# A change to a kernel

A Trainium2 kernel in Tile for eight cores. Each change is traced through the code before it is run; then its result is given, and at the end why.

## The inputs

From the reference program:

~~~python
D_MODEL = 1024
BATCH = 1
SEQ = 1024
DEPTH = 1
D_MIX = D_MODEL
W_A = D_MIX // 2
HA_HEAD_DIM = 128
HA_HEADS = W_A // HA_HEAD_DIM
W_B = D_MIX - W_A
HB_HEAD_DIM = 64
HB_HEADS = W_B // HB_HEAD_DIM
HGRN_CHUNK = 64
DECAY_LORA = max(32, int(round(1.8 * W_B ** 0.5 / 32)) * 32)
AAA_LORA = max(32, int(round(1.8 * W_B ** 0.5 / 32)) * 32)
GATE_LORA = max(32, int(round(0.6 * W_B ** 0.8 / 32)) * 32)
N_HGRN_COLS = 4 * W_A
N_RWKV_COLS = 3 * W_B + DECAY_LORA + AAA_LORA + GATE_LORA
D_IN_PROJ = N_HGRN_COLS + N_RWKV_COLS
D_FF = ((8 * D_MODEL // 3 + 255) // 256) * 256
NORM_EPS = 1e-6
RWKV_GN_EPS = 64e-5
L2_EPS = 1e-12
kernel_name = 'hybrid_hgrn2_rwkv7_macaron'
_first_inputs = setup_float32
~~~

The reference program's inputs, by name, type and shape, before any split over the cores:

~~~text
x: bfloat16 [1, 1024, 1024]
ffn1_norm: bfloat16 [1, 1024]
ffn1_w_gate: bfloat16 [1, 1024, 2816]
ffn1_w_up: bfloat16 [1, 1024, 2816]
ffn1_w_down: bfloat16 [1, 2816, 1024]
mix_norm: bfloat16 [1, 1024]
w_in: bfloat16 [1, 1024, 3744]
hgrn_lb_logits: bfloat16 [2, 512]
hgrn_out_norm: bfloat16 [1, 512]
rwkv_shift_mu: bfloat16 [1, 1696]
rwkv_w0: bfloat16 [1, 512]
rwkv_w2: bfloat16 [1, 32, 512]
rwkv_a0: bfloat16 [1, 512]
rwkv_a2: bfloat16 [1, 32, 512]
rwkv_g2: bfloat16 [1, 96, 512]
rwkv_k_k: bfloat16 [1, 512]
rwkv_k_a: bfloat16 [1, 512]
rwkv_r_k: bfloat16 [1, 8, 64]
rwkv_gn_w: bfloat16 [1, 512]
rwkv_gn_b: bfloat16 [1, 512]
w_out: bfloat16 [1, 1024, 1024]
ffn2_norm: bfloat16 [1, 1024]
ffn2_w_gate: bfloat16 [1, 1024, 2816]
ffn2_w_up: bfloat16 [1, 1024, 2816]
ffn2_w_down: bfloat16 [1, 2816, 1024]
final_norm: bfloat16 [1024]
~~~

## The kernel

This version passes the check below. Parts that the changes do not touch are left out, as marked.

~~~python
from contextlib import ExitStack
import ml_dtypes
import numpy as np
import concourse.bass as bass
import concourse.tile as tile
from concourse import mybir
_N_CORES = 8
C3 = ("core_a", "core_b", "hbm")
BF = mybir.dt.bfloat16
F32 = mybir.dt.float32
AF = mybir.ActivationFunctionType
OP = mybir.AluOpType
G8 = [list(range(8))]
EM05 = 0.6065306597126334
def input_shard_spec() -> dict[str, tuple]:
    return {
        "x": (None, C3, None),
        "ffn1_w_gate": (None, None, C3),
        "ffn1_w_up": (None, None, C3),
        "ffn1_w_down": (None, C3, None),
        "hgrn_lb_logits": (None, ("core_a", "core_b")),
        "rwkv_w0": (None, C3),
# ... lines 23 to 45 left out
def kernel(tc: tile.TileContext, ins: dict, outs: list) -> None:
    nc = tc.nc
    V, S, P, T = nc.vector, nc.scalar, nc.gpsimd, nc.tensor
    out = outs[0]
    def bc(ap, axis, n):
        a = ap.unsqueeze(axis)
        sh = list(a.shape)
        sh[axis] = n
        return a.to_broadcast(sh)
# ... lines 55 to 60 left out
    ):
        def bank():
            return pp.tile([128, 512], F32, name="b", tag="b", bufs=4)
        def hbank():
            return pp.tile([128, 512], F32, name="h", tag="h", bufs=2)
        def anybank(i):
            return hbank() if i % 3 == 2 else bank()
        tab_np = _tables()
        NT = tab_np.shape[1]
        tab = W.tile([128, NT], BF, name="tab")
# ... lines 71 to 74 left out
        mlT = [tab[:, 256 + 64 * k: 320 + 64 * k] for k in range(6)]
        msc = tab[:, 640:896]
        prow = W.tile([12, 128], BF, name="prow")
        nrow = W.tile([28, 128], BF, name="nrow")
        V.memset(prow[:], 0.0)
        w2f = W.tile([128, 128], BF, name="w2f")
        a2f = W.tile([128, 128], BF, name="a2f")
        P.memset(w2f[:], 0.0)
        P.memset(a2f[:], 0.0)
        def nrow_dma(eng, i, nm):
            eng.dma_start(out=nrow[8 * i:min(8 * i + 8, 28), :], in_=ins[nm].rearrange("o (k p) -> (o k) p", p=128))
        nrow_dma(nc.scalar, 0, "ffn1_norm")
        gcol = W.tile([128, 28], F32, name="gcol")
        nh = W.tile([128, 8], F32, name="nh")
        V.memset(nh[:], -0.5)
        x1 = W.tile([128, 1024], F32, name="x1")
        hall = W.tile([128, 8, 1032], BF, name="hall", tag="hall")
        P.memset(hall[:, :, 0:8], 0.0)
        hown = W.tile([128, 8, 136], BF, name="hown")
        wi_q = W.tile([128, 8, 128], BF, name="wi_q", tag="wi_q")
        wi_f = W.tile([128, 8, 128], BF, name="wi_f", tag="wi_f")
        wvi = W.tile([128, 8, 128], BF, name="wvi")
        wvm = W.tile([128, 8, 64], BF, name="wvm")
        muv = W.tile([128, 64], BF, name="muv")
        omv = W.tile([128, 64], F32, name="omv")
        wi_r = W.tile([128, 8, 64], BF, name="wi_r")
        wi_k = W.tile([128, 8, 64], BF, name="wi_k")
        wi_lo = W.tile([128, 8, 64], BF, name="wi_lo")
        wi_gl = W.tile([128, 8, 96], BF, name="wi_gl")
        g2 = W.tile([96, 512], BF, name="g2")
        wg2 = W.tile([128, 8, 2816], BF, name="wg2")
        wu2 = W.tile([128, 3, 2816], BF, name="wu2")
        oall = W.tile([128, 8, 128], BF, name="oall")
        orc = W.tile([128, 8, 128], BF, name="orc")
        ga = W.tile([128, 512], BF, name="ga")
        gb = W.tile([128, 512], BF, name="gb")
        small = W.tile([128, 64], F32, name="small")
        prm = W.tile([128, 24], F32, name="prm")
        rkb = W.tile([128, 1], BF, name="rkb")
        gnw = W.tile([128, 64], BF, name="gnw")
        gnb = W.tile([128, 64], BF, name="gnb")
        def rstd_of(dst, ss, n, scale, eps, scr):
            V.tensor_scalar(out=scr, in0=ss, scalar1=scale, scalar2=eps, op0=OP.mult, op1=OP.add)
            P.tensor_tensor(out=dst, in0=scr, in1=nh[:, 0:n], op=OP.pow)
        epc = W.tile([128, 4], F32, name="epc")
        for i, v in enumerate((1e-6, 64e-5, 1e-30, -0.6931471805599453)):
            V.memset(epc[:, i:i + 1], v)
        EPS = {1e-6: 0, 64e-5: 1}
        def rstd_act(dst, ss, scale, scr, eps=1e-6, after=None):
            with ExitStack() as es:
                if after is not None:
                    es.enter_context(tc.issue_after(after.ins))
                S.activation(out=scr, in_=ss, func=AF.Ln, scale=scale, bias=epc[:, EPS[eps]:EPS[eps] + 1])
                S.activation(out=dst, in_=scr, func=AF.Exp, scale=-0.5)
# ... lines 129 to 132 left out
        def wsl(c0, n, pid=None, step=0):
            a = ins["w_in"].rearrange("o (k p) n -> p (o k) n", p=128)
            if pid is None:
                return a[:, :, c0:c0 + n]
            return a[:, :, bass.ds(c0 + pid * step, n)]
        with tc.sbuf_pool(name="P1", bufs=1) as A:
            wg1 = A.tile([128, 8, 352], BF, name="wg1")
            wu1 = A.tile([128, 8, 352], BF, name="wu1")
            wd1 = A.tile([128, 3, 1024], BF, name="wd1")
            xo = A.tile([128, 1024], BF, name="xo")
# ... lines 143 to 147 left out
            wi_ga = A.tile([128, 8, 512], BF, name="wi_ga")
            wdr = ins["ffn1_w_down"]
            def load(dst, src):
                corner = dst[0:1, 0, 0:1] if len(dst.shape) == 3 else dst[0:1, 0:1]
                V.memset(corner, 0.0)
                nc.sync.dma_start(out=dst, in_=src)
            def prefetch(step):
                if step == 0:
                    load(wd1[:, 0:2, :], wdr[0, 0:256, :].rearrange("(k p) n -> p k n", p=128))
                    load(wd1[0:96, 2, :], wdr[0, 256:352, :])
                    load(wi_ga[:], wsl(1536, 512))
                elif step == 1:
                    load(wi_k[:], wsl(2560, 64, pid_s, 64))
                    load(wi_r[:], wsl(2048, 64, pid_s, 64))
                    load(wvi[:, :, 0:64], wsl(3072, 64, pid_s, 64))
                    load(wi_lo[:], wsl(3584, 64))
                    load(wi_f[:], wsl(512, 128, pid_s // 2, 128))
                    load(wi_q[:], wsl(0, 128, pid_s // 2, 128))
                    load(wvi[:, :, 64:128], wsl(1024, 64, pid_s, 64))
                    load(wi_gl[:], wsl(3648, 96))
                    load(g2[:], ins["rwkv_g2"][0])
                elif step < 4:
                    q = step - 2
                    load(wg2[:, 2 * q:2 * q + 2, :], wg2r[:, 2 * q:2 * q + 2, :])
                elif step == 6:
                    for q in (2, 3):
                        load(wg2[:, 2 * q:2 * q + 2, :], wg2r[:, 2 * q:2 * q + 2, :])
                    load(wu2[:, 0:2, :], wu2r[:, 0:2, :])
                    load(wu2[:, 2, :], wu2r[:, 2, :])
            aT = A.tile([128, 3, 1024], BF, name="aT")
            dg = A.tile([128, 128], BF, name="dg")
            def gather(src, gcol0):
                with tc.collective(replica_groups=G8, shared_outs=[hall[:]], sems=2) as cc:
                    for hh in range(2):
                        ps = bank()
                        for k4 in range(4):
                            kd = 4 * hh + k4
                            T.matmul(ps[:, k4 * 128:(k4 + 1) * 128], src[:, kd * 128:(kd + 1) * 128], dg[:], start=True, stop=True)
                        ks = slice(4 * hh, 4 * hh + 4)
                        V.tensor_tensor(out=hown[:, ks, 8:136], in0=ps[:].rearrange("p (k t) -> p k t", k=4), in1=bc(gcol[:, gcol0 + 4 * hh:gcol0 + 4 + 4 * hh], 2, 128), op=OP.mult)
                        inc = cc.remote_dma_broadcast_einops(hall[:, ks, 8:1032], hown[:, ks, 8:136], remote_sem=cc.sems[hh], repeat="R P K F -> S P K (R F)")
                        cc.wait_inc(cc.sems[hh], inc, acquire=[hall[:, ks, :]])
            S.preload_act_table_set("natural_log_exp_and_others")
            jk = A.tile([128, 1024], BF, name="jk", tag="jk", bufs=2)
# ... lines 192 to 218 left out
            def gu(ps, w, m, h, kds):
                mm = 128 if m < 2 else 96
                for kd in kds:
                    T.matmul(ps[0:mm, :], w[:, kd, m * 128:m * 128 + mm], hall[:, kd, 8 + h * 512:520 + h * 512], start=(kd == 0), stop=(kd == 7))
            def glu(pg, pu, m, h):
                mm = 128 if m < 2 else 96
                sg = A.tile([128, 512], BF, name="sg", tag="sg", bufs=2)
                si = S.activation(out=sg[0:mm, :], in_=pg[0:mm, :], func=AF.Silu)
                gi = V.tensor_tensor(out=aT[0:mm, m, h * 512:(h + 1) * 512], in0=sg[0:mm, :], in1=pu[0:mm, :], op=OP.mult)
                with tc.issue_after(gi.ins):
                    prefetch(3 * h + m)
# ... lines 230 to 241 left out
            part = A.tile([128, 8, 1024], BF, name="part")
            recv = A.tile([128, 8, 1024], BF, name="recv")
# ... lines 244 to 262 left out
            P.tensor_tensor(out=wvm[:], in0=wvi[:, :, 0:64], in1=bc(muv[:], 1, 8), op=OP.mult)
            P.tensor_tensor(out=wvi[:, :, 0:64], in0=wvi[:, :, 0:64], in1=bc(omv[:], 1, 8), op=OP.mult)
            PIECES = ((0, 512), (512, 256), (768, 256))
            ci = 0
            with tc.collective(replica_groups=G8, shared_outs=[recv[:]], sems=3) as cc:
                for pi, (c0, n) in enumerate(PIECES):
                    per = 512 // n
                    for t2 in range(8 // per):
                        ps = anybank(t2)
                        for u in range(per):
                            tt = per * t2 + u
                            for m in range(3):
                                mm = 128 if m < 2 else 96
                                T.matmul(ps[:, u * n:(u + 1) * n], aT[0:mm, m, tt * 128:(tt + 1) * 128], wd1[0:mm, m, c0:c0 + n], start=(m == 0), stop=(m == 2))
                        dst = part[:, per * t2:per * t2 + per, c0:c0 + n]
                        src = ps[:].rearrange("p (u n) -> p u n", u=per)
                        if t2 % 2 == 0:
                            S.copy(dst, src)
                        else:
                            V.tensor_copy(dst, src)
                    inc = cc.remote_dma_broadcast_einops(recv[:, :, c0:c0 + n], part[:, :, c0:c0 + n], remote_sem=cc.sems[pi], rearrange="R P S F -> S P R F")
                    cc.wait_inc(cc.sems[pi], inc, acquire=[recv[:, :, c0:c0 + n]])
            x1b = A.tile([128, 1024], BF, name="x1b")
            for pi, (c0, n) in enumerate(PIECES):
                cs = slice(c0, c0 + n)
                ps = bank()
                for r in range(8):
                    T.matmul(ps[:, 0:n], ident, recv[:, r, cs], start=(r == 0), stop=(r == 7))
                V.scalar_tensor_tensor(out=x1[:, cs], in0=ps[:, 0:n], scalar=0.5, in1=xo[:, cs], op0=OP.mult, op1=OP.add)
                jk = A.tile([128, 1024], BF, name="jk", tag="jk", bufs=2)
# ... lines 293 to 298 left out
            ps = bank()
            for kd in range(8):
                T.matmul(ps[:], hown[:, kd, 8:136], wi_ga[:, kd, :], start=(kd == 0), stop=(kd == 7))
            tga = A.tile([128, 512], F32, name="tga")
            S.activation(out=tga[:], in_=ps[:], func=AF.Tanh, scale=0.5)
            V.scalar_tensor_tensor(out=tga[:], in0=tga[:], scalar=1.0, in1=ps[:], op0=OP.add, op1=OP.mult)
            V.tensor_scalar(out=ga[:], in0=tga[:], scalar1=0.5, scalar2=None, op0=OP.mult)
        with tc.sbuf_pool(name="M", bufs=1, reuse_waits="tile") as M:
            etag = {"lox": "e0", "rn": "e0", "lw": "e1", "cP": "e2", "DI": "e2", "eX": "eX2", "oa": "ysb", "osq": "yt"}
            flat = lambda t: t[:].rearrange("p j t -> p (j t)")
            def e32(nm, shape=(8, 64)):
                return M.tile([128] + list(shape), F32, name=nm, tag=etag.get(nm, nm))
            def b1(nm):
                return M.tile([128, 8, 64], BF, name=nm, tag=nm)
            def b2(nm, tag=None, bufs=1):
                return M.tile([128, 8, 128], BF, name=nm, tag=tag or nm, bufs=bufs)
            def behind(*insts):
                st = ExitStack()
                for i in insts:
                    st.enter_context(tc.issue_after(i.ins))
                return st
            def psl(p):
                return slice(64 * p, 64 * p + 64)
            rmask = M.tile([128, 16, 64], BF, name="rmask", tag="rmask")
            P.memset(rmask[:], 1.0)
            P.memset(rmask[:, :, 0:1], 0.0)
            id64 = M.tile([128, 64], F32, name="id64")
            id64b = M.tile([128, 64], BF, name="id64b")
# ... lines 327 to 329 left out
            SC = M.tile([128, 8, 4, 64], BF, name="SC", tag="SC")
            GS = [slice(0, 4), slice(4, 8)]
            lastps = [None]
            def proj_shift(wt, halves=range(2), after=None):
                res = []
                for half in halves:
                    ps = bank()
                    o = ps[:, 0:260].rearrange("q (j t) -> q j t", j=4)
                    res.append(o)
                    for halo in range(2):
                        for kd in range(8):
                            for p in range(2):
                                if not halo:
                                    mov = hall[:, kd, 8 + 512 * half:520 + 512 * half].rearrange("q (j t) -> q j t", j=4)[:, :, psl(p)]
                                    dst = o[psl(p), :, 1:65]
                                else:
                                    st = 7 + 512 * half + 64 * p
                                    mov = hall[:, kd, st:st + 3 * 128 + 1:128].unsqueeze(2)
                                    dst = o[psl(p), :, 0:1]
                                with behind(*([after] if after is not None else [])):
                                    lastps[0] = T.matmul(dst, wt[:, kd, :], mov, start=(kd == 0), stop=(kd == 7), skip_group_check=True)
                return res
            def mix(pss, c, dst):
                om = 15 if c == 8 else 12 + c
                tmp = M.tile([128, 8, 64], F32, name="mixt", tag="mixt", bufs=2)
                for half in range(2):
                    o = pss[half]
                    hs = slice(4 * half, 4 * half + 4)
                    S.activation(out=tmp[:, hs, :], in_=o[:, :, 1:65], func=AF.Copy, scale=prm[:, om:om + 1])
                    V.scalar_tensor_tensor(out=dst[:, hs, :], in0=o[:, :, 0:64], scalar=prm[:, c:c + 1], in1=tmp[:, hs, :], op0=OP.mult, op1=OP.add)
            kx, rx = e32("kx"), e32("rx")
            lob, lot = b1("lob"), b1("lot")
            lox = e32("lox")
            mix(proj_shift(wi_lo), 8, lox)
            S.activation(out=lot[:], in_=lox[:], func=AF.Tanh)
            li = V.tensor_copy(lob[:], lox[:])
            with tc.issue_after(li.ins):
                prefetch(6)
            mix(proj_shift(wi_k), 1, kx)
            pz, pa = bank(), bank()
            T.matmul(pz[:], w2f[:], flat(lot), start=True, stop=True)
            pam = T.matmul(pa[:], a2f[:], flat(lob), start=True, stop=True)
            lw, asig = e32("lw"), e32("asig")
            S.activation(out=flat(lw), in_=pz[:], func=AF.Tanh, scale=0.5, bias=prm[:, 16:17])
            S.activation(out=flat(asig), in_=pa[:], func=AF.Tanh, scale=0.5, bias=prm[:, 17:18])
            kkr = e32("kkr")
            V.tensor_scalar(out=flat(kkr), in0=flat(kx), scalar1=prm[:, 5:6], scalar2=None, op0=OP.mult)
            sq = M.tile([128, 512], BF, name="sq", tag="sq")
            S.activation(out=sq[:], in_=flat(kx), func=AF.Square, scale=prm[:, 5:6])
            pre = tc.keep_in_program_order(S.preload_act_table_set("natural_log_exp_and_others"))
            V.tensor_scalar(out=flat(lw), in0=flat(lw), scalar1=1.0, scalar2=-0.5 * EM05, op0=OP.add, op1=OP.mult)
            cP = e32("cP")
            V.tensor_tensor_scan(out=flat(cP), data0=rmask[:, 0:8].rearrange("p j t -> p (j t)"), data1=flat(lw), initial=0.0, op0=OP.mult, op1=OP.add)
            eP, eN, eX, eC = e32("eP"), e32("eN"), e32("eX"), e32("eC")
            V.tensor_tensor(out=flat(eX), in0=flat(cP), in1=flat(lw), op=OP.subtract)
            pr_r = proj_shift(wi_r, (0,), pam)
            pss = bank()
            with behind(lastps[0]):
                ssm = T.matmul(pss[:], onesbd, sq[:], start=True, stop=True)
            pr_r += proj_shift(wi_r, (1,), ssm)
            ar = lastps[0]
            rn = e32("rn")
            with behind(pre):
                S.activation(out=flat(rn), in_=pss[:], func=AF.Ln, bias=epc[:, 2:3])
                S.activation(out=flat(rn), in_=flat(rn), func=AF.Exp, scale=-0.5)
                S.activation(out=flat(eN), in_=flat(cP), func=AF.Exp, scale=-1.0)
                S.activation(out=flat(eX), in_=flat(eX), func=AF.Exp)
                S.activation(out=flat(eP), in_=flat(cP), func=AF.Exp)
                V.tensor_tensor(out=eC[:], in0=bc(cP[:, :, 63], 2, 64), in1=cP[:], op=OP.subtract)
                elast = S.activation(out=flat(eC), in_=flat(eC), func=AF.Exp, bias=epc[:, 3:4])
            mix(pr_r, 0, rx)
            bt = e32("bt")
            AR = M.tile([128, 8, 2, 64], BF, name="AR", tag="AR")
            bh, kh, bp, kp, rk2 = (b1(n) for n in ("bh", "kh", "bp", "kp", "rk2"))
            for gs in GS:
                V.scalar_tensor_tensor(out=kkr[:, gs], in0=rn[:, gs], scalar=1e12, in1=kkr[:, gs], op0=OP.min, op1=OP.mult)
                V.scalar_tensor_tensor(out=AR[:, gs, 0, :], in0=kkr[:, gs], scalar=-1.0, in1=eX[:, gs], op0=OP.mult, op1=OP.mult)
                V.scalar_tensor_tensor(out=bt[:, gs], in0=asig[:, gs], scalar=1.0, in1=kkr[:, gs], op0=OP.add, op1=OP.mult)
                V.scalar_tensor_tensor(out=bh[:, gs], in0=bt[:, gs], scalar=0.5, in1=eN[:, gs], op0=OP.mult, op1=OP.mult)
            DI = e32("DI")
            P.tensor_tensor(out=DI[:], in0=bc(id64[:], 1, 8), in1=bc(eP[:, :, 63], 2, 64), op=OP.mult)
            msc4 = msc.rearrange("p (m t) -> p m t", m=4)
            lastmm = [None]
            def mmc(stat, mov, js, n=64):
                ps = bank()
                for p in range(2):
                    sl = psl(p)
                    for q, j in enumerate(js):
                        lastmm[0] = T.matmul(ps[sl, q * n:(q + 1) * n], stat(sl, j), mov(sl, j), start=True, stop=True, skip_group_check=True)
                return ps[:, 0:n * len(js)].rearrange("p (j t) -> p j t", t=n)
            GJ = (range(0, 4), range(4, 8))
            J8 = range(8)
            def scores_rb():
                ps = mmc(lambda sl, j: bh[sl, j, :], lambda sl, j: AR[sl, j, 1, :], J8)
                V.tensor_tensor(out=SC[:, :, 1, :], in0=ps, in1=bc(msc4[:, 1], 1, 8), op=OP.mult)
            def scores_k(g):
                ps = mmc(lambda sl, j: kh[sl, j, :], lambda sl, j: AR[sl, j].rearrange("p a t -> p (a t)"), GJ[g], 128)
                V.tensor_tensor(out=SC[:, GS[g], 2:4, :], in0=ps.rearrange("p j (m t) -> p j m t", m=2), in1=bc(msc4[:, 2:4], 1, 4), op=OP.mult)
            def tokmaj(src, dst):
                S.copy(dst, mmc(src, lambda sl, j: id64b[sl, :], J8))
            def sq64(nm, tag=None, bufs=1):
                return M.tile([128, 8, 64], BF, name=nm, tag=tag or nm, bufs=bufs)
            Tm = sq64("Tm", "TT", 2)
            Rm = sq64("Rm", "RR", 2)
            Am = [None] + [sq64(f"Am{l}", ("eN", "eX2", "bt", "k2", "kkr")[l - 1]) for l in range(1, 6)]
            for g in range(2):
                gs = GS[g]
                ps = mmc(lambda sl, j: bh[sl, j, :], lambda sl, j: AR[sl, j, 0, :], GJ[g])
                V.tensor_tensor(out=SC[:, gs, 0, :], in0=ps, in1=bc(msc4[:, 0], 1, 4), op=OP.mult)
                V.tensor_tensor(out=Rm[:, gs], in0=SC[:, gs, 0, :], in1=bc(mlT[0], 1, 4), op=OP.mult)
                V.tensor_tensor(out=Rm[:, gs], in0=Rm[:, gs], in1=bc(id64b[:], 1, 4), op=OP.add)
                pt = mmc(lambda sl, j: Rm[sl, j], lambda sl, j: id64b[sl, :], GJ[g])
                S.copy(Tm[:, gs], pt)
                V.tensor_tensor(out=Am[1][:, gs], in0=SC[:, gs, 0, :], in1=bc(mlT[1], 1, 4), op=OP.mult)
            V.tensor_tensor(out=AR[:, :, 1, :], in0=rx[:], in1=eP[:], op=OP.mult)
            V.tensor_scalar(out=flat(asig), in0=flat(asig), scalar1=prm[:, 6:7], scalar2=prm[:, 18:19], op0=OP.mult, op1=OP.add)
            k2 = e32("k2")
            V.tensor_tensor(out=flat(k2), in0=flat(kx), in1=flat(asig), op=OP.mult)
            V.scalar_tensor_tensor(out=flat(kh), in0=flat(k2), scalar=0.5, in1=flat(eN), op0=OP.mult, op1=OP.mult)
            for l in range(2, 6):
                (V if l == 2 else P).tensor_tensor(out=Am[l][:], in0=SC[:, :, 0, :], in1=bc(mlT[l], 1, 8), op=OP.mult)
            P.tensor_tensor(out=flat(bp), in0=flat(bt), in1=flat(eC), op=OP.mult)
            P.tensor_tensor(out=flat(kp), in0=flat(k2), in1=flat(eC), op=OP.mult)
            P.tensor_tensor(out=flat(rk2), in0=flat(rx), in1=flat(k2), op=OP.mult)
            def proj(wt, half):
                ps = hbank()
                for kd in range(8):
                    with behind(ar):
                        T.matmul(ps[:], wt[:, kd, :], hall[:, kd, 8 + 512 * half:8 + 512 * half + 512], start=(kd == 0), stop=(kd == 7))
                return ps[:]
            hg = M.tile([128, 4, 16, 64], F32, name="hg", tag="hg")
            thf, lf, hb, qs = hg[:, 0], hg[:, 1], hg[:, 2], hg[:, 3]
            fl = lambda t: t.rearrange("p n t -> p (n t)")
            HSL = [slice(0, 8), slice(8, 16)]
            for half in range(2):
                ps = proj(wi_f, half)
                with behind(elast):
                    S.activation(out=fl(thf[:, HSL[half]]), in_=ps, func=AF.Tanh, scale=-0.5)
            RH = M.tile([128, 8, 2, 64], BF, name="RH", tag="kx")
            bpt, kpt = b1("bpt"), b1("kpt")
            cb = M.tile([128, 8], F32, name="cb")
            bon = e32("yt")
            anc = {}
            def level(l, Tm, Rm):
                Xp = sq64("Xp", "Xp", 2)
                T2 = sq64("Tm", "TT", 2) if l < 5 else None
                R2 = sq64("Rm", "RR", 2)
                for g in range(2):
                    px = mmc(lambda sl, j: Am[l][sl, j], lambda sl, j: Tm[sl, j], GJ[g])
                    anc[l, "V"] = V.tensor_tensor(out=Xp[:, GS[g]], in0=px, in1=bc(id64b[:], 1, 4), op=OP.add)
                if l < 5:
                    for g in range(2):
                        pt = mmc(lambda sl, j: Rm[sl, j], lambda sl, j: Xp[sl, j], GJ[g])
                        S.copy(T2[:, GS[g]], pt)
                for g in range(2):
                    pr = mmc(lambda sl, j: Xp[sl, j], lambda sl, j: Rm[sl, j], GJ[g])
                    anc[l, "P"] = lastmm[0]
                    anc[l, "A"] = S.copy(R2[:, GS[g]], pr)
                return T2, R2
            Tm, Rm = level(1, Tm, Rm)
            for half in range(2):
                ps = proj(wi_q, half)
                tq = M.tile([128, 512], F32, name="tq", tag="mixt", bufs=2)
                with behind(elast):
                    tl = S.activation(out=tq[:], in_=ps, func=AF.Tanh, scale=0.5)
                V.scalar_tensor_tensor(out=fl(qs[:, HSL[half]]), in0=tq[:], scalar=1.0, in1=ps, op0=OP.add, op1=OP.mult)
            P.tensor_copy(hown[:, :, 7:8], hall[:, :, bass.ds(pid_g * 128 + 7, 1)])
            ps = hbank()
            for kd in range(8):
                with behind(ar):
                    T.matmul(ps[0:96, 0:129], wi_gl[:, kd, :], hown[:, kd, 7:136], start=(kd == 0), stop=(kd == 7))
            gl = M.tile([96, 128], F32, name="gl")
            glb = M.tile([96, 128], BF, name="glb")
            S.activation(out=gl[:], in_=ps[0:96, 1:129], func=AF.Copy, scale=prm[0:96, 22:23])
            V.scalar_tensor_tensor(out=gl[:], in0=ps[0:96, 0:128], scalar=prm[0:96, 11:12], in1=gl[:], op0=OP.mult, op1=OP.add)
            with behind(tl):
                tl = S.activation(out=gl[:], in_=gl[:], func=AF.Tanh, scale=0.5)
            P.tensor_scalar(out=glb[:], in0=gl[:], scalar1=0.5, scalar2=0.5, op0=OP.mult, op1=OP.add)
            with behind(tl):
                pre2 = S.preload_act_table_set("natural_log_exp_and_others")
            tokmaj(lambda sl, j: AR[sl, j, 0], RH[:, :, 1, :])
            Tm, Rm = level(2, Tm, Rm)
            vti = b2("vti")
            vt, vi = vti[:, :, 0:64], vti[:, :, 64:128]
            for g in range(2):
                ps = hbank()
                for j4 in range(4):
                    t0 = 8 + 128 * (4 * g + j4)
                    for kd in range(8):
                        with behind(ar):
                            T.matmul(ps[:, j4 * 128:(j4 + 1) * 128], hall[:, kd, t0:t0 + 128], wvi[:, kd, :], start=(kd == 0), stop=False, skip_group_check=True)
                        with behind(ar):
                            T.matmul(ps[:, j4 * 128:j4 * 128 + 64], hall[:, kd, t0 - 1:t0 + 127], wvm[:, kd, :], start=False, stop=(kd == 7), skip_group_check=True)
                S.copy(vti[:, 4 * g:4 * g + 4, :], ps[:].rearrange("p (j t) -> p j t", j=4))
            for g in range(2):
                scores_k(g)
            Tm, Rm = level(3, Tm, Rm)
            V.tensor_copy(RH[:, :, 0, :], mmc(lambda sl, j: SC[sl, j, 2, :], lambda sl, j: vt[sl, j], J8))
            scores_rb()
            tokmaj(lambda sl, j: bp[sl, j], bpt[:])
            Tm, Rm = level(4, Tm, Rm)
            tokmaj(lambda sl, j: kp[sl, j], kpt[:])
            V.tensor_copy(cb[:], mmc(lambda sl, j: rk2[sl, j, :], lambda sl, j: rkb[sl, :], J8, 1).rearrange("p j t -> p (j t)"))
            P.tensor_tensor(out=bon[:], in0=vt, in1=bc(cb[:], 2, 64), op=OP.mult)
            P.tensor_tensor(out=bon[:], in0=bon[:], in1=bc(gnb[:], 1, 8), op=OP.add)
            Tm, Rm = level(5, Tm, Rm)
            UZ = M.tile([128, 8, 2, 64], BF, name="UZ", tag="rx")
            for g in range(2):
                pu = mmc(lambda sl, j: Rm[sl, j], lambda sl, j: RH[sl, j].rearrange("p a t -> p (a t)"), GJ[g], 128)
                S.copy(UZ[:, GS[g]].rearrange("p j a t -> p j (a t)"), pu)
            MT, ST = b1("MT"), b1("ST")
            QT = sq64("QT", "asig")
            P.memset(ST[0:64, 0, :], 0.0)
            V.tensor_tensor(out=MT[:], in0=mmc(lambda sl, j: UZ[sl, j, 1], lambda sl, j: bpt[sl, j], J8), in1=DI[:], op=OP.add)
            pn = pp.tile([128, 2, 512], F32, name="pn", tag="pn", bufs=1)
            for p in range(2):
                sl, so = psl(p), psl(1 - p)
                for j in range(8):
                    T.matmul(pn[so, p, j * 64:(j + 1) * 64], bpt[sl, j], UZ[sl, j, 0], start=(j == 0), stop=False, skip_group_check=True)
                    T.matmul(pn[so, p, j * 64:(j + 1) * 64], kpt[sl, j], vt[sl, j], start=False, stop=False, skip_group_check=True)
            with tc.high_priority():
                for n in range(15):
                    j, p = n // 2, n % 2
                    sl, so = psl(p), psl(1 - p)
                    T.matmul(pn[so, p, j * 64:(j + 1) * 64], MT[sl, j], ST[sl, j], start=False, stop=True, skip_group_check=True)
                    V.tensor_copy(ST[so, (n + 1) // 2, :], pn[so, p, j * 64:(j + 1) * 64])
            V.tensor_tensor(out=QT[:], in0=mmc(lambda sl, j: UZ[sl, j, 1], lambda sl, j: SC[sl, j, 1, :], J8), in1=AR[:, :, 1, :], op=OP.add)
            st = M.tile([128, 6, 8], F32, name="st")
            ysb = e32("ysb")
            ysq = M.tile([128, 4, 64], F32, name="ysq", tag="sq")
            for g in range(2):
                gs = GS[g]
                py = bank()
                for j4 in range(4):
                    for sl in (psl(0), psl(1)):
                        j = 4 * g + j4
                        o = py[sl, j4 * 64:(j4 + 1) * 64]
                        T.matmul(o, SC[sl, j, 1, :], UZ[sl, j, 0], start=True, stop=False, skip_group_check=True)
                        T.matmul(o, SC[sl, j, 3, :], vt[sl, j], start=False, stop=False, skip_group_check=True)
                        T.matmul(o, QT[sl, j, :], ST[sl, j], start=False, stop=True, skip_group_check=True)
                yv = py[:, 0:256].rearrange("p (j t) -> p j t", j=4)
                V.tensor_reduce(out=st[:, 0, gs], in_=yv, axis=mybir.AxisListType.X, op=OP.add)
                V.tensor_scalar(out=st[:, 1, gs], in0=st[:, 0, gs], scalar1=1.0 / 64, scalar2=None, op0=OP.mult)
                V.tensor_tensor(out=ysb[:, gs], in0=yv, in1=bc(st[:, 1, gs], 2, 64), op=OP.subtract)
                S.activation(out=ysq[:], in_=ysb[:, gs], func=AF.Square)
                V.tensor_reduce(out=st[:, 2, gs], in_=ysq[:], axis=mybir.AxisListType.X, op=OP.add)
                rstd_act(st[:, 4, gs], st[:, 2, gs], 1.0 / 64, st[:, 3, gs], eps=64e-5, after=pre2)
                V.tensor_tensor(out=ysb[:, gs], in0=ysb[:, gs], in1=bc(gnw[:], 1, 4), op=OP.mult)
                V.tensor_tensor(out=ysb[:, gs], in0=ysb[:, gs], in1=bc(st[:, 4, gs], 2, 64), op=OP.mult)
                V.tensor_tensor(out=oall[:, gs, 64:128], in0=ysb[:, gs], in1=bon[:, gs], op=OP.add)
            with behind(pre2, anc[1, "V"]):
                hex_ = M.tile([128, 3, 16], F32, name="hex")
                qh = M.tile([128, 16, 64], BF, name="qh", tag="qh")
                khh = M.tile([128, 16, 64], BF, name="khh", tag="khh")
                for hs in HSL:
                    S.activation(out=fl(lf[:, hs]), in_=fl(thf[:, hs]), func=AF.Ln, scale=prm[:, 20:21], bias=prm[:, 21:22])
                    V.tensor_tensor_scan(out=fl(hb[:, hs]), data0=rmask[:, hs].rearrange("p n t -> p (n t)"), data1=fl(lf[:, hs]), initial=0.0, op0=OP.mult, op1=OP.add)
                    S.activation(out=fl(thf[:, hs]), in_=fl(thf[:, hs]), func=AF.Identity, scale=prm[:, 19:20], bias=prm[:, 19:20])
                    V.tensor_copy(hex_[:, 0, hs], hb[:, hs, 32])
                    V.tensor_copy(hex_[:, 1, hs], hb[:, hs, 63])
                    V.tensor_tensor(out=hex_[:, 2, hs], in0=hb[:, hs, 63], in1=hb[:, hs, 32], op=OP.subtract)
                    P.tensor_tensor(out=hb[:, hs], in0=hb[:, hs], in1=bc(hex_[:, 0, hs], 2, 64), op=OP.subtract)
                    S.activation(out=fl(lf[:, hs]), in_=fl(hb[:, hs]), func=AF.Exp, scale=-1.0)
                    S.activation(out=fl(hb[:, hs]), in_=fl(hb[:, hs]), func=AF.Exp)
                    P.tensor_tensor(out=fl(khh[:, hs]), in0=fl(thf[:, hs]), in1=fl(lf[:, hs]), op=OP.mult)
                    V.scalar_tensor_tensor(out=fl(qh[:, hs]), in0=fl(qs[:, hs]), scalar=0.5, in1=fl(hb[:, hs]), op0=OP.mult, op1=OP.mult)
                S.activation(out=hex_[:], in_=hex_[:], func=AF.Exp)
            with behind(anc[2, "P"], anc[2, "V"]):
                ktm = b2("ktm")
                for g in range(2):
                    ps = hbank()
                    for j4 in range(4):
                        j = 4 * g + j4
                        T.matmul(ps[:, j4 * 128:(j4 + 1) * 128], khh[:, 2 * j:2 * j + 2, :].rearrange("p n t -> p (n t)"), ident, start=True, stop=True, skip_group_check=True)
                    S.copy(ktm[:, GS[g]], ps[:].rearrange("p (j t) -> p j t", j=4))
                SH = sq64("SH")
                P.memset(SH[:, :, 0:32], 0.0)
                ps = hbank()
                for j in range(8):
                    for p in range(2):
# ... lines 610 to 613 left out
                psv = ps[:].rearrange("p (j t) -> p j t", j=8)
                V.tensor_tensor(out=SH[:, :, 32:64], in0=psv[:, :, 32:64], in1=bc(msc[:, 96:128], 1, 8), op=OP.mult)
                for rs in (slice(0, 32), slice(64, 96)):
                    V.tensor_tensor(out=SH[rs, :, 0:32], in0=psv[rs, :, 0:32], in1=bc(msc[rs, 64:96], 1, 8), op=OP.mult)
            with behind(anc[3, "P"], anc[3, "V"]):
                us = hg[:, 0].rearrange("p a b -> p (a b)").rearrange("p (v n) -> p v n", n=16)
                dm = hg[:, 1].rearrange("p a b -> p (a b)").rearrange("p (v n) -> p v n", n=16)
                sc_ = hg[:, 3].rearrange("p a b -> p (a b)").rearrange("p (v n) -> p v n", n=16)
                P.tensor_copy(dm, bc(hex_[:, 1, :], 1, 64))
                P.memset(dm[:, :, 0:1], 0.0)
                for p in range(2):
                    sl = psl(p)
                    pu = hbank()
                    for j in range(8):
                        T.matmul(pu[:, j * 64:(j + 1) * 64], ktm[sl, j, :], vi[sl, j], start=True, stop=True, skip_group_check=True)
                    V.tensor_tensor(out=us[:, :, p:16:2].rearrange("p v j -> p j v"), in0=pu[:].rearrange("p (j v) -> p j v", j=8), in1=bc(hex_[:, 2, p:16:2], 2, 64), op=OP.mult)
                sp = M.tile([128, 16, 64], BF, name="sp", tag="sp")
                for v in (slice(0, 32), slice(32, 64)):
                    V.tensor_tensor_scan(out=fl(sc_[:, v]), data0=fl(dm[:, v]), data1=fl(us[:, v]), initial=0.0, op0=OP.mult, op1=OP.add)
                    P.tensor_tensor(out=sp[:, 1:16, v], in0=sc_[:, v, 0:15].rearrange("p v n -> p n v"), in1=bc(hex_[:, 0, 1:16], 2, 32), op=OP.mult)
                P.memset(sp[:, 0, :], 0.0)
            with behind(anc[5, "P"]):
                po = hbank()
                for p in range(2):
                    sl = psl(p)
                    for j in range(8):
                        T.matmul(po[sl, j * 64:(j + 1) * 64], SH[sl, j, :], vi[sl, j], start=(j == 0), stop=False, skip_group_check=True)
                for p in range(2):
                    for j in range(8):
                        T.matmul(po[psl(p), j * 64:(j + 1) * 64], qh[:, 2 * j + p], sp[:, 2 * j + p], start=False, stop=True, skip_group_check=True)
                S.copy(oall[:, :, 0:64], po[:].rearrange("p (j t) -> p j t", j=8))
            ps = hbank()
            T.matmul(ps[:], glb[:], g2[:], start=True, stop=True)
            S.copy(gb[:], ps[:])
            with tc.collective(replica_groups=G8, shared_outs=[orc[:]], sems=2) as cc:
                for a in range(2):
                    cs = slice(64 * a, 64 * a + 64)
                    inc = cc.remote_dma_broadcast_einops(orc[:, :, cs], oall[:, :, cs], remote_sem=cc.sems[a], rearrange="R P S F -> S P R F")
                    cc.wait_inc(cc.sems[a], inc, acquire=[orc[:, :, cs]])
            CH = 1024
            wo = []
            for k, (pl, tg, nb) in enumerate([(M, "e0", 1), (M, "e1", 1), (M, "eP", 1), (M, "eC", 1), (M, "mixt", 2), (M, "mixt", 2), (W, "wi_q", 1), (W, "wi_f", 1)]):
                t = pl.tile([128, CH], BF, name=f"wo{k}", tag=tg, bufs=nb)
                nc.sync.dma_start(out=t[:], in_=woutr[:, k, :])
                wo.append(t)
            hl = W.tile([128, 8256], BF, name="hl", tag="hall")
# ... lines 660 to 664 left out
            def late_wd(k0, tags):
                for q, (tg, nb) in enumerate(tags):
                    k = k0 + q
                    wd[k] = M.tile([128, CH], BF, name=f"wd{k}", tag=tg, bufs=nb)
                    nc.sync.dma_start(out=wd[k][:], in_=wd2r[:, k, :])
            late_wd(0, [("eN", 1), ("eX2", 1), ("bt", 1), ("k2", 1), ("kkr", 1), ("Xp", 2), ("Xp", 2), ("TT", 2), ("TT", 2), ("RR", 2), ("RR", 2)])
            hgl = M.tile([128, 8192], BF, name="hgl", tag="hg")
# ... lines 672 to 679 left out
            scl = M.tile([128, 4096], BF, name="scl", tag="SC")
# ... lines 681 to 684 left out
            s2 = M.tile([128, 4, 8], F32, name="s2")
# ... lines 686 to 724 left out
            for c in range(6):
# ... lines 726 to 730 left out
                sg = M.tile([128, 512], F32, name="sg2", tag=("ysb", "yt")[c % 2])
                S.activation(out=sg[:, 0:n], in_=pg[:, 0:n], func=AF.Silu, scale=rs2)
                act = M.tile([128, 512], BF, name="act", tag=K1[2 * c])
# ... lines 734 to 737 left out
                at = M.tile([128, 4, 128], BF, name="at", tag=K1[2 * c + 1])
# ... lines 739 to 750 left out
            og = W.tile([128, 8, 1024], BF, name="og", tag="hall")
# ... lines 752 to 762 left out
~~~

## The check

Each version is built for the chip and then run in the instruction-level simulator with its race detector on. The run must end, and the outputs must be finite and agree with the reference within bounds. A version can fail by a data race, a semaphore race, a deadlock, NaN or inf, wrong values, a read of memory that it has not written, or a refusal by the build. The simulator fills memory that was never written with NaN and refuses most reads of bytes that still belong to an earlier tile. Tile gives a tile its slot at its first write; tiles of one tag take their slots in the order in which the code first writes them, while other ready work may be reordered; a deadlock over slots is found when the kernel is built.

## Change 1, to the kernel above

~~~diff
--- before.py
+++ after.py
@@ -357,6 +357,16 @@
                     hs = slice(4 * half, 4 * half + 4)
                     S.activation(out=tmp[:, hs, :], in_=o[:, :, 1:65], func=AF.Copy, scale=prm[:, om:om + 1])
                     V.scalar_tensor_tensor(out=dst[:, hs, :], in0=o[:, :, 0:64], scalar=prm[:, c:c + 1], in1=tmp[:, hs, :], op0=OP.mult, op1=OP.add)
+            def proj(wt, half, after):
+                ps = hbank()
+                for kd in range(8):
+                    with behind(after):
+                        lastps[0] = T.matmul(ps[:], wt[:, kd, :], hall[:, kd, 8 + 512 * half:8 + 512 * half + 512], start=(kd == 0), stop=(kd == 7))
+                return ps[:]
+            hg = M.tile([128, 4, 16, 64], F32, name="hg", tag="hg")
+            thf, lf, hb, qs = hg[:, 0], hg[:, 1], hg[:, 2], hg[:, 3]
+            fl = lambda t: t.rearrange("p n t -> p (n t)")
+            HSL = [slice(0, 8), slice(8, 16)]
             kx, rx = e32("kx"), e32("rx")
             lob, lot = b1("lob"), b1("lot")
             lox = e32("lox")
@@ -365,7 +375,10 @@
             li = V.tensor_copy(lob[:], lox[:])
             with tc.issue_after(li.ins):
                 prefetch(6)
-            mix(proj_shift(wi_k), 1, kx)
+            pr_k = proj_shift(wi_k)
+            ka = lastps[0]
+            mix(pr_k, 1, kx)
+            fps = [proj(wi_f, 0, ka)]
             pz, pa = bank(), bank()
             T.matmul(pz[:], w2f[:], flat(lot), start=True, stop=True)
             pam = T.matmul(pa[:], a2f[:], flat(lob), start=True, stop=True)
@@ -382,11 +395,11 @@
             V.tensor_tensor_scan(out=flat(cP), data0=rmask[:, 0:8].rearrange("p j t -> p (j t)"), data1=flat(lw), initial=0.0, op0=OP.mult, op1=OP.add)
             eP, eN, eX, eC = e32("eP"), e32("eN"), e32("eX"), e32("eC")
             V.tensor_tensor(out=flat(eX), in0=flat(cP), in1=flat(lw), op=OP.subtract)
-            pr_r = proj_shift(wi_r, (0,), pam)
             pss = bank()
-            with behind(lastps[0]):
+            with behind(pam):
                 ssm = T.matmul(pss[:], onesbd, sq[:], start=True, stop=True)
-            pr_r += proj_shift(wi_r, (1,), ssm)
+            fps.append(proj(wi_f, 1, ssm))
+            pr_r = proj_shift(wi_r, range(2), lastps[0])
             ar = lastps[0]
             rn = e32("rn")
             with behind(pre):
@@ -397,15 +410,20 @@
                 S.activation(out=flat(eP), in_=flat(cP), func=AF.Exp)
                 V.tensor_tensor(out=eC[:], in0=bc(cP[:, :, 63], 2, 64), in1=cP[:], op=OP.subtract)
                 elast = S.activation(out=flat(eC), in_=flat(eC), func=AF.Exp, bias=epc[:, 3:4])
+            for half in range(2):
+                with behind(elast):
+                    S.activation(out=fl(thf[:, HSL[half]]), in_=fps[half], func=AF.Tanh, scale=-0.5)
             mix(pr_r, 0, rx)
             bt = e32("bt")
             AR = M.tile([128, 8, 2, 64], BF, name="AR", tag="AR")
             bh, kh, bp, kp, rk2 = (b1(n) for n in ("bh", "kh", "bp", "kp", "rk2"))
+            bhi = None
             for gs in GS:
-                V.scalar_tensor_tensor(out=kkr[:, gs], in0=rn[:, gs], scalar=1e12, in1=kkr[:, gs], op0=OP.min, op1=OP.mult)
-                V.scalar_tensor_tensor(out=AR[:, gs, 0, :], in0=kkr[:, gs], scalar=-1.0, in1=eX[:, gs], op0=OP.mult, op1=OP.mult)
-                V.scalar_tensor_tensor(out=bt[:, gs], in0=asig[:, gs], scalar=1.0, in1=kkr[:, gs], op0=OP.add, op1=OP.mult)
-                V.scalar_tensor_tensor(out=bh[:, gs], in0=bt[:, gs], scalar=0.5, in1=eN[:, gs], op0=OP.mult, op1=OP.mult)
+                with behind(*([bhi] if bhi is not None else [])):
+                    V.scalar_tensor_tensor(out=kkr[:, gs], in0=rn[:, gs], scalar=1e12, in1=kkr[:, gs], op0=OP.min, op1=OP.mult)
+                    V.scalar_tensor_tensor(out=bt[:, gs], in0=asig[:, gs], scalar=1.0, in1=kkr[:, gs], op0=OP.add, op1=OP.mult)
+                    V.scalar_tensor_tensor(out=AR[:, gs, 0, :], in0=kkr[:, gs], scalar=-1.0, in1=eX[:, gs], op0=OP.mult, op1=OP.mult)
+                    bhi = V.scalar_tensor_tensor(out=bh[:, gs], in0=bt[:, gs], scalar=0.5, in1=eN[:, gs], op0=OP.mult, op1=OP.mult)
             DI = e32("DI")
             P.tensor_tensor(out=DI[:], in0=bc(id64[:], 1, 8), in1=bc(eP[:, :, 63], 2, 64), op=OP.mult)
             msc4 = msc.rearrange("p (m t) -> p m t", m=4)
@@ -431,7 +449,7 @@
                 return M.tile([128, 8, 64], BF, name=nm, tag=tag or nm, bufs=bufs)
             Tm = sq64("Tm", "TT", 2)
             Rm = sq64("Rm", "RR", 2)
-            Am = [None] + [sq64(f"Am{l}", ("eN", "eX2", "bt", "k2", "kkr")[l - 1]) for l in range(1, 6)]
+            Am = [None] + [sq64(f"Am{l}", ("e0", "eX2", "e1", "kkr", "bt")[l - 1]) for l in range(1, 6)]
             for g in range(2):
                 gs = GS[g]
                 ps = mmc(lambda sl, j: bh[sl, j, :], lambda sl, j: AR[sl, j, 0, :], GJ[g])
@@ -440,31 +458,9 @@
                 V.tensor_tensor(out=Rm[:, gs], in0=Rm[:, gs], in1=bc(id64b[:], 1, 4), op=OP.add)
                 pt = mmc(lambda sl, j: Rm[sl, j], lambda sl, j: id64b[sl, :], GJ[g])
                 S.copy(Tm[:, gs], pt)
-                V.tensor_tensor(out=Am[1][:, gs], in0=SC[:, gs, 0, :], in1=bc(mlT[1], 1, 4), op=OP.mult)
-            V.tensor_tensor(out=AR[:, :, 1, :], in0=rx[:], in1=eP[:], op=OP.mult)
-            V.tensor_scalar(out=flat(asig), in0=flat(asig), scalar1=prm[:, 6:7], scalar2=prm[:, 18:19], op0=OP.mult, op1=OP.add)
-            k2 = e32("k2")
-            V.tensor_tensor(out=flat(k2), in0=flat(kx), in1=flat(asig), op=OP.mult)
-            V.scalar_tensor_tensor(out=flat(kh), in0=flat(k2), scalar=0.5, in1=flat(eN), op0=OP.mult, op1=OP.mult)
+                anc0 = V.tensor_tensor(out=Am[1][:, gs], in0=SC[:, gs, 0, :], in1=bc(mlT[1], 1, 4), op=OP.mult)
             for l in range(2, 6):
                 (V if l == 2 else P).tensor_tensor(out=Am[l][:], in0=SC[:, :, 0, :], in1=bc(mlT[l], 1, 8), op=OP.mult)
-            P.tensor_tensor(out=flat(bp), in0=flat(bt), in1=flat(eC), op=OP.mult)
-            P.tensor_tensor(out=flat(kp), in0=flat(k2), in1=flat(eC), op=OP.mult)
-            P.tensor_tensor(out=flat(rk2), in0=flat(rx), in1=flat(k2), op=OP.mult)
-            def proj(wt, half):
-                ps = hbank()
-                for kd in range(8):
-                    with behind(ar):
-                        T.matmul(ps[:], wt[:, kd, :], hall[:, kd, 8 + 512 * half:8 + 512 * half + 512], start=(kd == 0), stop=(kd == 7))
-                return ps[:]
-            hg = M.tile([128, 4, 16, 64], F32, name="hg", tag="hg")
-            thf, lf, hb, qs = hg[:, 0], hg[:, 1], hg[:, 2], hg[:, 3]
-            fl = lambda t: t.rearrange("p n t -> p (n t)")
-            HSL = [slice(0, 8), slice(8, 16)]
-            for half in range(2):
-                ps = proj(wi_f, half)
-                with behind(elast):
-                    S.activation(out=fl(thf[:, HSL[half]]), in_=ps, func=AF.Tanh, scale=-0.5)
             RH = M.tile([128, 8, 2, 64], BF, name="RH", tag="kx")
             bpt, kpt = b1("bpt"), b1("kpt")
             cb = M.tile([128, 8], F32, name="cb")
@@ -486,9 +482,18 @@
                     anc[l, "P"] = lastmm[0]
                     anc[l, "A"] = S.copy(R2[:, GS[g]], pr)
                 return T2, R2
+            with behind(anc0):
+                V.tensor_tensor(out=AR[:, :, 1, :], in0=rx[:], in1=eP[:], op=OP.mult)
+                V.tensor_scalar(out=flat(asig), in0=flat(asig), scalar1=prm[:, 6:7], scalar2=prm[:, 18:19], op0=OP.mult, op1=OP.add)
+                k2 = e32("k2")
+                V.tensor_tensor(out=flat(k2), in0=flat(kx), in1=flat(asig), op=OP.mult)
+                V.scalar_tensor_tensor(out=flat(kh), in0=flat(k2), scalar=0.5, in1=flat(eN), op0=OP.mult, op1=OP.mult)
+            P.tensor_tensor(out=flat(bp), in0=flat(bt), in1=flat(eC), op=OP.mult)
+            P.tensor_tensor(out=flat(kp), in0=flat(k2), in1=flat(eC), op=OP.mult)
+            P.tensor_tensor(out=flat(rk2), in0=flat(rx), in1=flat(k2), op=OP.mult)
             Tm, Rm = level(1, Tm, Rm)
             for half in range(2):
-                ps = proj(wi_q, half)
+                ps = proj(wi_q, half, ar)
                 tq = M.tile([128, 512], F32, name="tq", tag="mixt", bufs=2)
                 with behind(elast):
                     tl = S.activation(out=tq[:], in_=ps, func=AF.Tanh, scale=0.5)
@@ -509,6 +514,9 @@
                 pre2 = S.preload_act_table_set("natural_log_exp_and_others")
             tokmaj(lambda sl, j: AR[sl, j, 0], RH[:, :, 1, :])
             Tm, Rm = level(2, Tm, Rm)
+            for g in range(2):
+                scores_k(g)
+            Tm, Rm = level(3, Tm, Rm)
             vti = b2("vti")
             vt, vi = vti[:, :, 0:64], vti[:, :, 64:128]
             for g in range(2):
@@ -521,9 +529,6 @@
                         with behind(ar):
                             T.matmul(ps[:, j4 * 128:j4 * 128 + 64], hall[:, kd, t0 - 1:t0 + 127], wvm[:, kd, :], start=False, stop=(kd == 7), skip_group_check=True)
                 S.copy(vti[:, 4 * g:4 * g + 4, :], ps[:].rearrange("p (j t) -> p j t", j=4))
-            for g in range(2):
-                scores_k(g)
-            Tm, Rm = level(3, Tm, Rm)
             V.tensor_copy(RH[:, :, 0, :], mmc(lambda sl, j: SC[sl, j, 2, :], lambda sl, j: vt[sl, j], J8))
             scores_rb()
             tokmaj(lambda sl, j: bp[sl, j], bpt[:])
@@ -552,7 +557,7 @@
                     j, p = n // 2, n % 2
                     sl, so = psl(p), psl(1 - p)
                     T.matmul(pn[so, p, j * 64:(j + 1) * 64], MT[sl, j], ST[sl, j], start=False, stop=True, skip_group_check=True)
-                    V.tensor_copy(ST[so, (n + 1) // 2, :], pn[so, p, j * 64:(j + 1) * 64])
+                    S.copy(ST[so, (n + 1) // 2, :], pn[so, p, j * 64:(j + 1) * 64])
             V.tensor_tensor(out=QT[:], in0=mmc(lambda sl, j: UZ[sl, j, 1], lambda sl, j: SC[sl, j, 1, :], J8), in1=AR[:, :, 1, :], op=OP.add)
             st = M.tile([128, 6, 8], F32, name="st")
             ysb = e32("ysb")
~~~

### Trace

1. Hunks in order.
 - `proj` moves up, gains `after`, and sets `lastps[0]`. `hg` (tag "hg"), `thf/lf/hb/qs`, `fl` and `HSL` move up.
 - `pr_k`/`ka` are split out. `proj(wi_f, 0, ka)` takes an "h" bank before `pz, pa`.
 - `pss` now follows `pam`. `proj(wi_f, 1, ssm)` follows it, then both halves of `pr_r` ("b" banks).
 - The two Tanh reads of `fps` move to just after `elast`.
 - In the `GS` loop, `bt` and `AR` swap and the second trip goes behind `bhi`.
 - `Am` tags become e0, eX2, e1, kkr, bt.
 - `AR[:, :, 1]`, `asig`, `k2`, `kh` go behind `anc0`. `bp`, `kp`, `rk2` follow.
 - `scores_k` and `level(3)` move before `vti`.
 - The `ST` copy moves from V to S.

2. Names. `proj` reads `lastps`, `behind` and `hbank`, all defined earlier. Its calls supply `ka`, `ssm` and `ar`. The gl and vti matmuls still use `ar`, now the last matmul of `wi_r` half 1. `anc0` leaves the loop as the g=1 write. `k2` is bound before `kp` and `rk2` use it. `behind()` with no arguments on the first `GS` trip returns an empty stack. No name is read unbound.

3. The "h" tag has 2 slots: can holding both `fps` banks stall the kernel? First writes run: wi_f half 0 (one slot), wi_f half 1 (the other), wi_q half 0, wi_q half 1, gl, vti 0, vti 1, ktm. The wi_q half 0 tile needs wi_f half 0 released, which is the Tanh behind `elast`. `elast` needs `eC`, hence `cP`, hence `lw`, hence `pz`. None of these needs an "h" bank. No hbank() call stands between the two `fps` tiles and their reads. Each proj covers 512 fp32, one whole bank, with start at kd=0 and stop at kd=7. Matmuls for other banks falling between them cannot clear its bits, because the Trainium skill's PSUM page limits a first matmul's clear to its own bank.

4. The "b" tag has 4 slots. First writes: lo0, lo1, k0, k1, pz (slot of lo0), pa (lo1), pss (k0), r0 (k1), r1 (pz's slot). `pz` waits on `mix(..., 8, lox)`. `pss` waits on `mix(pr_k, 1, kx)`, which is also needed for `sq`. r1 waits on the `lw` Tanh reading `pz`. Could the TensorE order close a cycle? The chain is `pam`, `ssm`, wi_f half 1, r0, r1. `ssm` needs `sq` from `kx`, with k0 and k1 already computed. r1 needs `lw`, which needs only `pz`. No link points forward.

5. `wi_f` is loaded by prefetch step 1 in the FFN part. The early proj reads it and `hall` with Tile's own dependencies, so the move needs no new wait in the code. The `after` edges act on TensorE only. `thf` is now written before `mix(pr_r, 0, rx)` on ScalarE. Its later readers, `lf` and `khh`, sit behind `pre2`, still after it.

6. `GS` loop. In trip 1 `kkr` is scaled, then `bt` reads `asig` and `kkr`, then `AR` reads `kkr` and `eX`, then `bh` reads `bt` and `eN`. `bt` and `AR` do not read each other, so the swap leaves values alone. Trip 2 uses slice 4:8 behind `bhi` on the same engine, which is only program order.

7. Am tags, one slot each.
 - e0: `lox`, `rn`, `Am[1]`. `rn` is last read by the `kkr` line, before `bh` and hence before the scores.
 - eX2: `eX`, `Am[2]`. `eX` is last read by `AR[..0..]`.
 - e1: `lw`, `Am[3]`. `lw` is read by the scan and the subtract, both early.
 - kkr: `kkr`, `Am[4]`. `kkr` is last read by the `AR`/`bt` lines.
 - bt: `bt`, `Am[5]`. `bt` is read by `bh` and also by `P.tensor_tensor(out=flat(bp), in0=flat(bt), ...)`, which stands after the `Am[5]` write in the code and on the same engine.

8. Is the last one a slot deadlock? `Am[5]` waits for `bp`. `bp` needs only `bt`, `eC` and its own slot, has no `behind` edge on `Am[5]`, and is not a tile of tag "bt". It is ready work that may be scheduled ahead. `kp` and `rk2` need `k2`, not `Am[5]`. So the graph has no cycle there.

9. Does `behind(anc0)` create one? `anc0` needs `SC[:, :, 0]` and the e0 slot; these come from `bh` and `AR[..., 0, :]`, not from `AR[..., 1, :]`, `k2` or `kh`. Formerly `Am[1]` needed `eN` freed by `kh`; with `kh` now behind `anc0`, that old tag would have closed a cycle. The tag is now "e0", so `kh` may read `eN` after `Am[1]` is written. Likewise `Am[4]` no longer waits for `k2`. The retagging and the new edge fit together.

10. In-place `asig`: `bt` reads the old values, then the `asig` scale overwrites. Both are on VectorE with a tracked write-after-read, and `anc0` comes later than both `bt` trips. `RH` (tag kx) is first written by the `tokmaj` after `level(1)`; `kx`'s last reader `k2` does not need `RH`. `UZ` (rx) and `QT` (asig) come later still.

11. Level order. `scores_k` needs `kh` and `AR[..1..]`, both produced before `level(1)` in the code, and writes `SC[..., 2:4]`. `RH[:, :, 0]` reads `SC[..., 2]` and `vt`, both still written before it. `level(3)` uses `Am[3]` and the two-slot TT, RR and Xp tags, in the same order of first writes. `anc[3, ...]` are set earlier than their use.

12. Later owners: wo0 in e0 follows `level(1)`, wo1 in e1 follows `level(3)`, and the late_wd tiles follow `Am[2]`, `Am[5]` and `Am[4]`. Every last reader precedes in the code, and none needs wo or wd. The K1 tags are left out; no tag's size grows, since Am tiles are 1 KiB in 2 KiB tags.

13. `S.copy(ST[so, ...], pn[so, p, ...])`: ScalarE may read fp32 PSUM and write bf16 SBUF. n=0 writes ST[64:128, 0] from bank 0; n=7 (j=3, p=1) writes ST[0:64, 4] from bank 1; n=14 (j=7, p=0) writes ST[64:128, 7]. Matmul n+1 reads what copy n wrote, so the chain is serial. Bank conflicts with TensorE are covered by Tile's tracking within the tile. Source and destination partitions agree.

14. Forecast: no step ends in a fault. The riskiest access is the `Am[1]` write beside `kh` now held behind it, closed by the "e0" tag whose former tile `rn` is finished by the `kkr` line. Next is `Am[5]` over `bt`, closed by `bp` being independent of it. The run should end with unchanged values.

Verdict before the run: it passes the check (chance of passing: 83 in 100).

### Result

The version passed the check.

## Why change 1 passed

A near version deadlocked:

~~~text
concourse.bass_interp.DeadlockException: Deadlock detected!
Tile wd16_1957 (needed by I-1958, InstDMACopy from kernel.py::674) is waiting for a slot of tag 'rmask' of pool 'M' (bufs=1); all of that tag's slots are held by rmask_581.
Tile wd20_1965 (needed by I-1966, InstDMACopy from kernel.py::674) is waiting for a slot of tag 'SH' of pool 'M' (bufs=1); all of that tag's slots are held by SH_1791.
Tile Am1_889 (needed by I-916, InstTensorTensor from kernel.py::461) is waiting for a slot of tag 'eN' of pool 'M' (bufs=1); all of that tag's slots are held by eN_774.
[cut]
~~~

From that version to this one:

~~~diff
--- before.py
+++ after.py
@@ -450,5 +450,5 @@
             Tm = sq64("Tm", "TT", 2)
             Rm = sq64("Rm", "RR", 2)
-            Am = [None] + [sq64(f"Am{l}", ("eN", "eX2", "bt", "k2", "kkr")[l - 1]) for l in range(1, 6)]
+            Am = [None] + [sq64(f"Am{l}", ("e0", "eX2", "e1", "kkr", "bt")[l - 1]) for l in range(1, 6)]
             for g in range(2):
                 gs = GS[g]
~~~

The riskiest edge is `with behind(anc0):`. It holds the VectorE instructions that build `AR[:, :, 1, :]`, `asig`, `k2` and `kh` until the second write of `Am[1]`. The `kh` line is the last read of `eN`.

Under the near version's tag list, `Am[1]` takes tag "eN" with one slot. Its first write needs the `eN` tile released, the release needs `kh`, and `kh` is held behind the later `Am[1]` write. The message prints one side: `Am1_889 (needed by I-916, InstTensorTensor ...)` waits for tag 'eN' "held by eN_774". That `kh` is the missing reader follows from the code, as the message does not name it. The 'rmask' and 'SH' waits are likely downstream of the stall.

The passing line gives `Am[1]` tag "e0". The earlier tile `rn` has its last read in the `kkr` line, which feeds `bh` and so comes before `SC` and `Am[1]`. In the kernel before the change the "eN" tag was safe because `kh` had no edge from `anc0`.

Deciding rule, from the way Tile releases a tile and from the message: a one-slot tag passes on only after every accessor of the old tile. Nothing reaches a chip from that build.

The trace in hindsight. The forecast was right. Step 9 decided it: it saw that `kh` behind `anc0` with the old tag closes a cycle, and that "e0" opens it, which is the `Am1`/`eN` wait in the message.

Step 5's "Its later readers, `lf` and `khh`, sit behind `pre2`" holds for `khh` only through data: `khh` is a Pool instruction and `behind(pre2, anc[1, "V"])` adds edges only on ScalarE and VectorE, but `khh` reads the `thf` and `lf` that ScalarE writes behind `pre2`, so it still comes after it.

The pass settles step 8's doubt: `Am[5]` over `bt`, with `bp` later in the code on the same engine, builds without a deadlock. It also settles step 3's, two "h" banks held until the Tanh reads.

To carry over. When a change adds an issue-order edge behind a write, check whether any instruction held by that edge is the last reader of the tile whose single slot that write must take.
